# A change to a kernel

A Trainium2 kernel in Tile. Each change is traced through the code before it is run; then its result is given, and at the end why.

## The inputs

From the reference program:

~~~python
D_MODEL = 1024
BATCH = 1
SEQ = 1024
DEPTH = 1
D_MIX = D_MODEL
ATTN_HEADS = 4
QK_NOPE_DIM = 128
QK_ROPE_DIM = 64
QK_HEAD_DIM = QK_NOPE_DIM + QK_ROPE_DIM
V_HEAD_DIM = 128
ATTN_WIDTH = ATTN_HEADS * V_HEAD_DIM
Q_LORA_RANK = 256
KV_LORA_RANK = 128
ROPE_THETA = 10000.0
Q_BLOCK = 128
LRU_WIDTH = D_MIX - ATTN_WIDTH
LRU_HEADS = 4
LRU_BLOCK = LRU_WIDTH // LRU_HEADS
CONV_WIDTH = 4
LRU_C = 8.0
IN_SPLITS = [Q_LORA_RANK,
             Q_LORA_RANK + KV_LORA_RANK,
             Q_LORA_RANK + KV_LORA_RANK + QK_ROPE_DIM,
             Q_LORA_RANK + KV_LORA_RANK + QK_ROPE_DIM + LRU_WIDTH]
IN_PROJ_WIDTH = Q_LORA_RANK + KV_LORA_RANK + QK_ROPE_DIM + 2 * LRU_WIDTH
N_GROUPS = 4
EXPERTS_PER_GROUP = 8
N_EXPERTS = N_GROUPS * EXPERTS_PER_GROUP
TOP_K = 2
D_FF_EXPERT = 256
MOE_BLOCK = 128
EPS = 1e-6
kernel_name = 'hymba_mla_rglru_hmoe_adaln_layer'
~~~

## The kernel

This version passes the check below. Parts that the changes do not touch are left out, as marked.

~~~python
import numpy as np
from contextlib import ExitStack
import concourse.bass as bass
import concourse.tile as tile
from concourse import mybir
from concourse._compat import with_exitstack
from concourse.masks import make_identity
F32 = mybir.dt.float32
F32R = mybir.dt.float32r
BF = mybir.dt.bfloat16
I32 = mybir.dt.int32
U32 = mybir.dt.uint32
AF = mybir.ActivationFunctionType
OP = mybir.AluOpType
AX = mybir.AxisListType
PSUM = bass.MemoryType.PSUM
DRAM = bass.MemoryType.DRAM
D = 1024
S = 1024
NT = 8
H = 4
NE = 32
FF = 256
NBLK = 36
NX = 2
NHALF = 12
EPS = 1e-6
NEG = -1.0e30
TWO_PI = 6.283185307179586
COLS = [("c", 8), ("n1g", 8), ("qa", 2), ("kva", 1), ("cw", 16), ("cb", 4), ("ba", 4), ("bx", 4),
        ("lam", 4), ("gq", 1), ("gk", 1), ("ao", 4), ("lo", 4), ("bada", 16), ("n2g", 8)]
COFF = {}
_o = 0
# ... lines 34 to 36 left out
NCOL = _o
ROWS = [("gqp", 64), ("gkp", 64), ("freq", 32), ("br", 36)]
ROFF = {}
# ... lines 40 to 43 left out
NROW = _o
FT = [("kl", 0), ("ql", 0), ("ql", 1), ("kr", 0), ("xl", 0), ("xl", 1), ("xl", 2), ("xl", 3),
      ("gl", 0), ("gl", 1), ("gl", 2), ("gl", 3)]
CAP = [128] * 7 + [96] * 7 + [64] * 2 + [32] * 16
EXTRA = {2: [128, 96], 3: [128, 32], 4: [64]}
EBASE = {2: 0, 3: 2, 4: 4}
NST = 5
NOV = NST + 32
PAIR = [[(7 + i, 0, 0, 3), (16 + i, 0, 3, 1)] for i in range(7)]
FULL = {p: [(p, 0, 0, 4)] for p in range(7)}
TAIL2 = [(2, 2, 0, 3), (23, 0, 3, 1)]
MIX = [(3, 2, 0, 1), (24, 0, 1, 1), (4, 1, 2, 2)]
DUO = [(14, 0, 0, 2), (15, 0, 2, 2)]
SMALL = [[(25 + j, 0, j, 1) for j in range(4)], [(29 + j, 0, j, 1) for j in range(3)]]
UNITS = [FULL[0], FULL[1], PAIR[0], PAIR[1], FULL[2], [(2, 1, 0, 4)], TAIL2, PAIR[2], FULL[3], [(3, 1, 0, 4)], FULL[4], MIX,
         SMALL[0], PAIR[3], FULL[5], PAIR[4], DUO, SMALL[1], PAIR[5], PAIR[6], FULL[6]]
ORDER = [g[0] for u in UNITS for g in u if g[1] == 0]
LEAD = 5
OPT = {
    "ph": [
        {"tags": {"pp": "A", "pt": "C", "pg": "C", "pkv": "C", "pq": "C", "pm": "D", "pm2": "E", "pmc": "E", "pc": "E",
                  "pk": "E", "ptq": "E", "ptk": "E", "ptk2": "E"}, "n": {"A": 3, "C": 2, "D": 1, "E": 2}},
        {"tags": {"pS": "A", "ptP": "C", "po": "D", "pkv": "E", "pq": "E", "ptq": "E", "ptk": "E", "ptk2": "E", "pc2": "E"},
         "n": {"A": 3, "C": 2, "D": 1, "E": 2}},
        {"tags": {"pL": "A", "pA": "A", "ptab": "D", "pth": "E", "pr": "E", "ppos": "E", "pbr": "E", "pc2": "E"},
         "n": {"A": 4, "D": 1, "E": 3}},
        {"tags": {"pgu": "A", "py": "B", "py1": "B", "pxe": "C", "pht": "E", "pcn": "E", "pP": "E", "pT": "E", "psort": "E",
                  "pto": "E"}, "n": {"A": 2, "B": 2, "C": 2, "E": 2}},
    ],
    "P": "V", "in_lo": "V", "xc_lo": "V", "lk_lo": "G", "wk_lo": "G", "ii": "G", "g1": "G", "h2": "G", "hi": "VS",
    "pt": "VS", "gl0": 6, "ovn": 1, "fly": 4, "lo": "VVVV", "ptc": "SV", "lw": 1, "sqL": "G",
}
FCOL = {"ql": 0, "kl": 256, "kr": 384, "xl": 448, "gl": 960}
def drain(g):
    for _ in g:
        pass
def merge(*gs):
    live = [[iter(g), n, 0] for g, n in gs]
    while live:
        m = min(live, key=lambda r: (r[2] + 1) / r[1])
        try:
            next(m[0])
            m[2] += 1
        except StopIteration:
            live.remove(m)
@with_exitstack
def layer(ctx, tc, A, out, dbg=None, stop=None):
    nc = tc.nc
    V, SC, G, T, SY = nc.vector, nc.scalar, nc.gpsimd, nc.tensor, nc.sync
    const = ctx.enter_context(tc.tile_pool(name="const", bufs=1))
    big = ctx.enter_context(tc.tile_pool(name="big", bufs=1))
    c2 = ctx.enter_context(tc.tile_pool(name="c2", bufs=1))
    smc = ctx.enter_context(tc.tile_pool(name="smc", bufs=4))
    stage = ctx.enter_context(ExitStack())
    sm = stage.enter_context(tc.tile_pool(name="sm1", bufs=4))
    dram = ctx.enter_context(tc.tile_pool(name="dram", bufs=1, space=DRAM))
    def blk(name, dt=F32):
        return big.tile([128, 1024], dt, name=name, tag="b", bufs=NBLK)
    def half(name, dt=F32):
        return big.tile([128, 512], dt, name=name, tag="h", bufs=NHALF)
    EN = {"V": V, "S": SC, "G": G}
    cur = {}
    def phase(n):
        if "st" in cur:
            cur["st"].close()
        cur["st"] = ctx.enter_context(ExitStack())
        cur["ps"] = cur["st"].enter_context(tc.tile_pool(name=f"ps{n}", bufs=1, space=PSUM))
        cur["n"] = n
    def bank(name):
        ph = OPT["ph"][cur["n"]]
        tg = ph["tags"][name]
        return cur["ps"].tile([128, 512], F32, name=name, tag=tg, bufs=ph["n"][tg])
    def copy(o, i, who):
        if who == "S":
            SC.activation(o, i, AF.Copy)
        else:
            V.tensor_copy(o, i)
    def xtile(name):
        return big.tile([128, 1024], F32, name=name, tag="x", bufs=NX)
    def dump(name, ap):
        if dbg is not None and name in dbg:
            SY.dma_start(dbg[name], ap)
    def rsq(o, ss, mul, eps, shape):
        x = smc.tile(shape, F32, name="rs_x")
        V.tensor_scalar(x, ss, mul, eps, op0=OP.mult, op1=OP.add)
        yield
        i = smc.tile(shape, I32, name="rs_i")
        V.tensor_scalar(i, x.bitcast(I32), 1, None, op0=OP.logical_shift_right)
        yield
        y = smc.tile(shape, F32, name="rs_y")
        V.tensor_scalar(y.bitcast(I32), i, -1, 0x5F3759DF, op0=OP.mult, op1=OP.add)
        yield
        t = smc.tile(shape, F32, name="rs_t")
        for it in range(3):
# ... lines 138 to 142 left out
            yield
    def split(src, hi, lo, scale=None, eng=None):
        if scale is None:
            SC.activation(hi, src, AF.Copy)
            (eng or V).tensor_sub(lo, src, hi)
        else:
            SC.activation(hi, src, AF.Copy, scale=scale)
            V.scalar_tensor_tensor(lo, src, scale, hi, op0=OP.mult, op1=OP.subtract)
    def mm3(o, lhi, llo, rhi, rlo, first, last):
        T.matmul(o, lhi, rhi, start=first, stop=False)
        T.matmul(o, lhi, rlo, start=False, stop=False)
        T.matmul(o, llo, rhi, start=False, stop=last)
    def t3(ap, t):
        return ap.rearrange("p (t f) -> p t f", t=t)
    phase(0)
    col = const.tile([128, NCOL], F32, name="col")
    SC.dma_start(col, A["cols"])
    xs = {}
    def load_x(hf):
        for t in range(hf * 4, hf * 4 + 4):
            xs[t] = blk("xt")
            SY.dma_start(xs[t], A["x"][t * 128:(t + 1) * 128, :])
    wraw, wsp, gws = {}, {}, {}
    def load_in(i):
        if i >= len(FT):
            return
        kind, j = FT[i]
        M = 64 if kind == "kr" else 128
        f0 = FCOL[kind] + j * 128
        w = blk("win")
        v = t3(w, 8)[:, :, :M]
        SY.dma_start(v, A["w_in"][:, f0:f0 + M].rearrange("(k p) f -> p k f", p=128))
        wraw[i] = v
    def load_gate(j):
        g = half("gw")
        for c, nm in enumerate(("wa", "wx")):
            SY.dma_start(g[:, c * 128:c * 128 + 128], A["lru_" + nm][j])
        hl = half("gws", F32R)
        split(g[:, :256], hl[:, :256], hl[:, 256:])
        for c, nm in enumerate(("wa", "wx")):
            gws[j, nm] = hl[:, c * 128:c * 128 + 128], hl[:, 256 + c * 128:384 + c * 128]
    def split_in(i):
        if i >= len(FT):
            return
        M = 64 if FT[i][0] == "kr" else 128
        w = wraw.pop(i)
        wh, wl = (t3(blk(n, F32R), 8)[:, :, :M] for n in ("winh", "winl"))
        split(w, wh, wl, eng=EN[OPT["in_lo"]])
        wsp[i] = (wh, wl)
# ... lines 192 to 205 left out
    row = const.tile([128, NROW], F32, name="row")
    SC.dma_start(row, bass.AP(tensor=A["rows"].tensor, offset=A["rows"].offset, ap=[[0, 128], [1, NROW]]))
    pos_i = const.tile([128, NT], I32, name="pos_i")
    SC.dma_start(pos_i, A["pos_c"])
    def C(n, j=None):
        o, w = COFF[n]
        return col[:, o:o + w] if j is None else col[:, o + j:o + j + 1]
    def RW(n):
        o, w = ROFF[n]
        return row[:, o:o + w]
    ident = const.tile([128, 128], F32, name="ident")
    make_identity(nc, ident)
    dif = const.tile([128, 256], I32, name="dif")
    G.iota(dif, pattern=[[1, 256]], base=0, channel_multiplier=-1)
    iota = const.tile([128, 128], F32, name="iota")
    G.iota(iota, pattern=[[1, 128]], base=0, channel_multiplier=0, allow_small_or_imprecise_dtypes=True)
    tokc = const.tile([128, NT + 1], F32, name="tokc")
    G.iota(tokc, pattern=[[128, NT + 1]], base=0, channel_multiplier=1, allow_small_or_imprecise_dtypes=True)
    tokm = const.tile([128, NT], F32, name="tokm")
    V.tensor_scalar(tokm, tokc[:, :NT], -float(S), None, op0=OP.add)
    identb = const.tile([128, 128], BF, name="identb")
    V.tensor_copy(identb, ident)
    ones_f = const.tile([128, 128], F32, name="ones_f")
    V.memset(ones_f, 1.0)
    ones_c = ones_f[:, 0:1]
    ones_b = const.tile([128, 128], BF, name="ones_b")
    V.memset(ones_b, 1.0)
    mask = const.tile([128, 256], BF, name="mask")
    V.tensor_scalar(mask, dif, 0.0, NEG, op0=OP.is_gt, op1=OP.mult)
    keyc = const.tile([128, 32], F32, name="keyc")
    V.tensor_scalar(keyc, iota[:, :32], -1.0, 31.0, op0=OP.mult, op1=OP.add)
    V.tensor_scalar(keyc[:, 0:1], iota[:, 0:1], 400000.0, None, op0=OP.add)
    V.tensor_scalar(keyc[:, 1:2], iota[:, 0:1], 200000.0, None, op0=OP.add)
    tri = const.tile([128, 128], BF, name="tri")
    V.tensor_scalar(tri, dif[:, :128], 0.0, None, op0=OP.is_gt)
    cs = const.tile([128, 8], F32, name="cs")
    SC.activation(cs, C("c"), AF.Silu)
    cs32 = const.tile([128, 8, 32], F32, name="cs32")
    V.tensor_copy(cs32, cs[:, :, None].to_broadcast([128, 8, 32]))
    ss8 = const.tile([128, NT], F32, name="ss8")
    ssx = const.tile([128, NT, 2], F32, name="ssx")
    iv8 = const.tile([128, NT], F32, name="iv8")
    xT = [None] * 8
    def stats(hf):
        hs = slice(hf * 4, hf * 4 + 4)
        for t in range(hf * 4, hf * 4 + 4):
            for a in range(2):
                SC.activation(half("sq"), xs[t][:, a * 512:a * 512 + 512], AF.Square, accum_out=ssx[:, t, a:a + 1])
        V.tensor_add(ss8[:, hs], ssx[:, hs, 0], ssx[:, hs, 1])
        drain(rsq(iv8[:, hs], ss8[:, hs], 1.0 / D, EPS, [128, 4]))
        for t in range(hf * 4, hf * 4 + 4):
            V.tensor_scalar(xs[t], xs[t], iv8[:, t:t + 1], None, op0=OP.mult)
    def turn(hf):
        for k in range(8):
            pt = bank("pt")
            for j in range(4):
                T.transpose(pt[:, j * 128:(j + 1) * 128], xs[hf * 4 + j][:, k * 128:(k + 1) * 128], ident)
            xT[k] = half("xT")
            if hf:
                lift(k, pt, hf)
            else:
                copy(xT[k], pt, OPT["pt"][k % 2])
# ... lines 268 to 272 left out
    def rotary():
        posf = const.tile([128, NT], F32, name="posf")
# ... lines 275 to 280 left out
        MAG = 12582912.0
# ... lines 282 to 286 left out
        def trunc(v, bits):
            m, e = np.frexp(v)
            return float(np.ldexp(np.floor(m * 2.0 ** bits) / 2.0 ** bits, e))
# ... lines 290 to 295 left out
        PI = 3.1415925
# ... lines 297 to 313 left out
    sp4 = const.tile([128, 4], F32, name="sp4")
    lx, le, ld, l2, lp = (const.tile([128, 4], F32, name=n) for n in ("lx", "le", "ld", "l2", "lp"))
    V.scalar_tensor_tensor(lx, C("lam"), -1.0, C("lam"), op0=OP.mult, op1=OP.max)
    SC.activation(le, lx, AF.Exp, scale=-1.0)
    V.tensor_scalar(ld, le, 2.0, None, op0=OP.add)
# ... lines 319 to 327 left out
    V.scalar_tensor_tensor(lp, lp, 2.0, lx, op0=OP.mult, op1=OP.add)
    V.tensor_scalar(sp4, lp, 4.0, None, op0=OP.mult)
    sp8 = const.tile([128, 4], F32, name="sp8")
# ... lines 331 to 341 left out
    modc = const.tile([128, 16], F32, name="modc")
    V.tensor_add(modc, pm2[:, :16], C("bada"))
    sh1 = modc[:, 0:8]
    sc1 = const.tile([128, 8], F32, name="sc1")
    V.scalar_tensor_tensor(sc1, modc[:, 8:16], 1.0, C("n1g"), op0=OP.add, op1=OP.mult)
    hTh, hTl = [blk("hTh", F32R) for _ in range(8)], [blk("hTl", F32R) for _ in range(8)]
    def lift(k, src, hf):
        ns = slice(hf * 512, hf * 512 + 512)
        SC.activation(xT[k], src, AF.Identity, scale=sc1[:, k:k + 1], bias=sh1[:, k:k + 1])
        copy(hTh[k][:, ns], xT[k], OPT["hi"][k % 2])
        EN[OPT["lo"][k % 4]].tensor_sub(hTl[k][:, ns], xT[k], hTh[k][:, ns])
    for k in range(8):
        lift(k, xT[k], 0)
    mod_d = dram.tile([6144], F32, name="mod_d")
    mc = {g: const.tile([128, 16], F32, name=f"mc{g}") for g in (1, 2)}
# ... lines 357 to 384 left out
    r_q = const.tile([128, NT], F32, name="r_q")
    ssr = const.tile([128, NT], F32, name="ssr")
    krr = t3(half("krr"), NT)
    hold = {}
    def rope(dst, src, n, nm, t0, tmp):
        a, b = tabs[nm]
        V.tensor_mul(dst, src, a[:, t0:t0 + n])
        V.tensor_mul(tmp[:, :, 0:32], src[:, :, 32:64], b[:, t0:t0 + n, 0:32])
        V.tensor_mul(tmp[:, :, 32:64], src[:, :, 0:32], b[:, t0:t0 + n, 32:64])
        V.tensor_add(dst, dst, tmp)
    def project(i, n):
        M = 64 if FT[i][0] == "kr" else 128
        wh, wl = wsp[i]
        pp = hold[i] = bank("pp")
        for k in range(8):
            mm3(pp[:M], wh[:, k], wl[:, k], hTh[k][:, NS[n]], hTl[k][:, NS[n]], k == 0, k == 7)
            if k % 4 == 3:
                yield
    NS = [slice(0, 512), slice(512, 1024)]
# ... lines 404 to 408 left out
        xr, xc, hi, lo = hold["conv"]
# ... lines 410 to 421 left out
    def gate_mm(j):
        for nm in ("wa", "wx"):
            hi, lo = gws.pop((j, nm))
            gt = gts[j, nm] = blk("gt_" + nm)
            for n in range(2):
                pg = bank("pg")
                mm3(pg, hi, lo, xch[j][:, NS[n]], xcl[j][:, NS[n]], True, True)
                SC.activation(gt[:, NS[n]], pg, AF.Sigmoid, bias=C("ba" if nm == "wa" else "bx", j))
# ... lines 430 to 451 left out
    ssq = const.tile([128, 3, NT], F32, name="ssq")
    r_k = const.tile([128, NT], F32, name="r_k")
    latk = []
    def sq_cols(pp, n, j):
        sq = half("sqq")
        SC.activation(sq, pp, AF.Square)
        pc = bank("pc")
        for t in range(4):
            T.matmul(pc[:, t:t + 1], sq[:, t * 128:(t + 1) * 128], ones_c, start=True, stop=True)
        V.tensor_copy(ssq[:, j, n * 4:n * 4 + 4], pc[:, :4])
    def lat_q(i, n):
        j = FT[i][1]
        pp = hold.pop(i)
        if n == 0:
            lq[j] = blk("latq")
        SC.activation(lq[j][:, NS[n]], pp, AF.Copy, scale=C("qa", j))
        sq_cols(pp, n, j)
        if (j, n) == (1, 1):
            V.tensor_add(ssq[:, 0], ssq[:, 0], ssq[:, 1])
            drain(rsq(r_q, ssq[:, 0], 1.0 / 256, EPS, [128, NT]))
            latq.extend([lq[0], lq[1]])
    def lat_k(i, n):
        pp = hold.pop(i)
        if n == 0:
            lq["k"] = blk("latkh", F32R), blk("latkl", F32R)
        lkh, lkl = lq["k"]
        split(pp, lkh[:, NS[n]], lkl[:, NS[n]], scale=C("kva", 0))
        sq_cols(pp, n, 2)
        if n == 1:
            latk.extend([lkh, lkl])
            drain(rsq(r_k, ssq[:, 2], 1.0 / 128, EPS, [128, NT]))
# ... lines 483 to 497 left out
    def gelu(i, n):
        j = FT[i][1]
        pp = hold.pop(i)
        ge = half("gelu")
        SC.activation(ge, pp, AF.Gelu_apprx_tanh)
        V.tensor_mul(lru[j][:, NS[n]], lru[j][:, NS[n]], ge)
        if j == 0:
            SC.activation(sqL[:, NS[n]], lru[j][:, NS[n]], AF.Square)
        else:
            SC.activation(ge, lru[j][:, NS[n]], AF.Square)
            EN[OPT["sqL"]].tensor_add(sqL[:, NS[n]], sqL[:, NS[n]], ge)
    def evac(i, n):
        {"kl": lat_k, "ql": lat_q, "kr": k_rope, "xl": conv, "gl": gelu}[FT[i][0]](i, n)
    gg = const.tile([128, 1], F32, name="gg")
    V.tensor_mul(gg, C("gq"), C("gk"))
    wq = sm.tile([128, 2, 768], F32, name="wq", bufs=1)
# ... lines 514 to 522 left out
    rst = big.tile([128, 1024], BF, name="rst", tag="h", bufs=NHALF)
    rcap = big.tile([128, 1024], BF, name="rcap", tag="h", bufs=NHALF)
    rsti = blk("rsti", I32)
    SY.dma_start(rsti, bass.AP(tensor=A["pos_r"].tensor, offset=A["pos_r"].offset, ap=[[0, 128], [1, S]]))
# ... lines 527 to 534 left out
    V.tensor_scalar(rst, rsti, 0, None, op0=OP.is_equal)
# ... lines 536 to 558 left out
    sqL = blk("sqL")
    SCALE = 192.0 ** -0.5
    attn = [None] * 4
    sqA = None
    def prep(h, P):
# ... lines 564 to 582 left out
        ssk = sm.tile([128, NT], F32, name="ssk")
        V.tensor_reduce(ssk, t3(sq, NT), op=OP.add, axis=AX.X)
# ... lines 585 to 587 left out
        ik = sm.tile([128, NT], F32, name="ik")
# ... lines 589 to 595 left out
        ssh = sm.tile([128, NT], F32, name="ssh")
        Q = {}
        qst = {}
        def q_mm(t0):
# ... lines 600 to 604 left out
            qn = sm.tile([128, 2, 128], F32, name="qn", bufs=2)
            SC.activation(qn, pq[:, :, :128], AF.Copy)
            sqh = sm.tile([128, 2, 192], F32, name="sqh2", bufs=1)
            SC.activation(sqh, pq, AF.Square)
            qp = sm.tile([128, 2, 128], F32, name="qp", bufs=2)
            tm = sm.tile([128, 2, 64], F32, name="qtmp", bufs=1)
# ... lines 611 to 652 left out
        sq_ = sm.tile([128, NT], F32, name="scq", bufs=2)
        r2 = sm.tile([128, NT], F32, name="r2")
# ... lines 655 to 659 left out
        V.scalar_tensor_tensor(sq_, sq_, SCALE, r_q, op0=OP.mult, op1=OP.mult)
        yield
        nsq = sm.tile([128, NT], F32, name="nscq", bufs=2)
        V.tensor_scalar(nsq, sq_, -1.0, None, op0=OP.mult)
        P.update(scq=sq_, nscq=nsq)
    NPREP = 4 + 2 + 12 + 1 + 8 + 4 + 2 + 12 + 1
    def scores(P, i):
# ... lines 667 to 669 left out
        W = max(256, (i + 1) * 128)
# ... lines 671 to 676 left out
        mx = sm.tile([128, 2], F32, name="mx")
# ... lines 678 to 693 left out
        nb = sm.tile([128, 1], F32, name="nb")
        m1 = mx[:, 1:2] if len(ch) == 2 else mx[:, 0:1]
        V.tensor_scalar(nb, mx[:, 0:1], m1, P["nscq"][:, i:i + 1], op0=OP.max, op1=OP.mult)
        l = sm.tile([128, 2], F32, name="l")
# ... lines 698 to 702 left out
    def probs(i, PT):
        Pt, l, nch = hold.pop(("P", i))
        rl = sm.tile([128, 1], F32, name="rl")
# ... lines 706 to 721 left out
    def new_pt(g):
        return [blk("PT").rearrange("p (j q) -> p j q", j=4) for _ in range(0, 2 * (g + 1), 4)]
    def values(h, P, g, PT):
# ... lines 725 to 737 left out
        else:
            sq = sm.tile([128, 256], F32, name="sqa", bufs=2)
# ... lines 740 to 742 left out
    def attention(h, P, done=None):
# ... lines 744 to 746 left out
        PT = {}
# ... lines 748 to 758 left out
    def gl_steps():
        for i in range(8, 12):
            load_in(i + 2)
            split_in(i + 1)
            for n in range(2):
                yield from project(i, n)
                evac(i, n)
                yield
    P = {}
    gl = gl_steps()
    for _ in range(OPT["gl0"]):
# ... lines 770 to 788 left out
    def mod_row(nm, i):
        mrow[nm] = blk("m_" + nm)
        SY.dma_start(mrow[nm], bass.AP(tensor=mod_d.tensor, offset=mod_d.offset + i * 1024, ap=[[0, 128], [1, 1024]]))
    mod_row("g1", 2)
    mA, mL = [None] * 4, [None] * 4
    def out_w(fs):
        raws = []
        for f in fs:
            w = blk("wo")
            SY.dma_start(w, A["w_out"][f * 128:(f + 1) * 128, :])
            raws.append(w)
        for f, w in zip(fs, raws):
            woh[f], wol[f] = blk("woh", F32R), blk("wol", F32R)
            EN[OPT["g1"]].tensor_mul(w, w, mrow["g1"])
            split(w, woh[f], wol[f], scale=C("ao", f) if f < 4 else C("lo", f - 4))
            yield
    def out_l():
        for g in range(4):
            mL[g] = blk("mLh", F32R), blk("mLl", F32R)
        for j in range(4):
            for g in range(4):
                gs = slice(g * 256, g * 256 + 256)
                split(lru[j][:, gs], mL[g][0][:, j * 256:j * 256 + 256], mL[g][1][:, j * 256:j * 256 + 256])
                yield
    ivL = c2.tile([128, NT], F32, name="ivL")
    ivA = c2.tile([128, NT], F32, name="ivA")
    ss2 = c2.tile([128, NT, 2], F32, name="ss2")
    def norms(iv, sq, ts):
        n = len(ts)
        pc = bank("pc2")
        for t in ts:
            T.matmul(pc[:, t:t + 1], sq[:, t * 128:(t + 1) * 128], ones_c, start=True, stop=True)
        drain(rsq(iv[:, ts[0]:ts[0] + n], pc[:, ts[0]:ts[0] + n], 1.0 / 512, EPS, [128, n]))
    def out_a(g):
        mA[g] = blk("mAh", F32R), blk("mAl", F32R)
        split(attn[g], mA[g][0], mA[g][1])
        norms(ivA, sqA, [2 * g, 2 * g + 1])
    def chain(*gs):
        for g in gs:
            yield from g
    for h in range(H):
        Pn = {}
        if h + 1 < H:
            merge((attention(h, P), 50), (prep(h + 1, Pn), NPREP))
        else:
            norms(ivL, sqL, list(range(NT)))
            merge((attention(h, P, out_a), 50), (chain(out_w([4, 5, 6, 7]), out_l()), 22))
        P = Pn
    if stop == "attn":
        for h in range(H):
            for g in range(4):
                if dbg is not None:
                    SY.dma_start(dbg[f"attn{h}"][:, g * 256:g * 256 + 256], attn[g][:, h * 256:h * 256 + 256])
        return
    stage.close()
    phase(2)
    sm = stage.enter_context(tc.tile_pool(name="sm2", bufs=2))
    for nm, i in (("sh2", 3), ("sc2", 4), ("g2", 5)):
        mod_row(nm, i)
    G2 = blk("G2")
    SY.dma_start(G2, bass.AP(tensor=A["norm2_g"].tensor, offset=A["norm2_g"].offset, ap=[[0, 128], [1, 1024]]))
    V.scalar_tensor_tensor(G2, mrow["sc2"], 1.0, G2, op0=OP.add, op1=OP.mult)
    h2_d = dram.tile([S, D], F32, name="h2_d")
    NXE = 2
    xe = [blk("xe") for _ in range(NXE)]
    for t in xe:
        G.memset(t, 0.0)
    SY.dma_start(out[S:S + 128, :], xe[0])
    wr = t3(half("wr")[:, :288], 8)
    SY.dma_start(wr, A["w_r"])
    wrg = c2.tile([128, 8, 36], F32, name="wrg")
    gc = c2.tile([128, 8], F32, name="gc")
# ... lines 861 to 867 left out
    brow = c2.tile([128, 36], F32, name="brow")
    V.tensor_add(brow, pbr[:, :36], RW("br"))
    drain(out_w([0, 1, 2, 3]))
    slot = c2.tile([128, NT, 2], F32, name="slot")
    M1 = c2.tile([128, NT, 32], F32, name="M1")
    M2 = c2.tile([128, NT, 32], F32, name="M2")
    macc = c2.tile([128, 32], BF, name="macc")
    V.memset(macc, 0.0)
    lpad = c2.tile([128, 2, 8], F32, name="lpad")
    V.memset(lpad, -3.0e38)
    rec = c2.tile([128, NT, 2, 2], F32, name="rec")
    ptab = bank("ptab")[:, :64]
    St = [dict() for _ in range(NT)]
    def w_mm(t, n):
# ... lines 882 to 898 left out
    def norm2(t):
        w = [sm.tile([128, 1], F32, name=f"nv{i}", bufs=2) for i in range(5)]
        V.tensor_add(w[0], ss2[:, t, 0:1], ss2[:, t, 1:2])
        V.tensor_scalar(w[0], w[0], 1.0 / D, EPS, op0=OP.mult, op1=OP.add)
        V.tensor_scalar(w[1].bitcast(I32), w[0].bitcast(I32), 1, None, op0=OP.logical_shift_right)
        V.tensor_scalar(w[2].bitcast(I32), w[1].bitcast(I32), -1, 0x5F3759DF, op0=OP.mult, op1=OP.add)
        for i, (c, a) in enumerate(((3.0, -0.5), (3.0, -0.5), (3.0, -0.5))):
            V.scalar_tensor_tensor(w[3], w[2], w[0], w[2], op0=OP.mult, op1=OP.mult)
            V.tensor_scalar(w[3], w[3], -0.5, 1.5, op0=OP.mult, op1=OP.add)
            V.tensor_mul(w[2] if i < 2 else w[4], w[3], w[2])
        St[t]["iv"] = w[4]
    def h2_rows(t):
        x1 = St[t]["x"]
        tsl = slice(t * 128, t * 128 + 128)
        G.dma_start(out[tsl, :], x1)
        h2 = sm.tile([128, D], F32, name="h2", bufs=2)
        V.scalar_tensor_tensor(h2, x1, St[t]["iv"], G2, op0=OP.mult, op1=OP.mult)
        EN[OPT["h2"]].tensor_add(h2, h2, mrow["sh2"])
        SY.dma_start(h2_d[tsl, :], h2)
    def x1_t(t):
        x1 = St[t]["x"]
        xT = [half("x1T") for _ in range(2)]
        for a in range(2):
            pt = bank("pth")
            for b in range(4):
                k = a * 4 + b
                T.transpose(pt[:, b * 128:(b + 1) * 128], x1[:, k * 128:(k + 1) * 128], ident)
            SC.activation(xT[a], pt, AF.Copy)
        St[t]["x1T"] = xT
    def router(t):
        xT = St[t].pop("x1T")
        pr = bank("pr")
        for k in range(8):
            T.matmul(pr[:, :36], xT[k // 4][:, (k % 4) * 128:(k % 4) * 128 + 128], wrg[:, k], start=(k == 0), stop=(k == 7))
        St[t]["pr"] = pr
    def route(t):
        pr = St[t].pop("pr")
        L = sm.tile([128, 36], F32, name="L", bufs=2)
# ... lines 937 to 941 left out
        g8 = sm.tile([128, 8], F32, name="g8", bufs=2)
        V.max(g8, lp8)
        yield
        gi = sm.tile([128, 8], U32, name="gi", bufs=2)
        V.max_index(gi, g8, lp8)
        ng = sm.tile([128, 1], F32, name="ng")
        V.tensor_scalar(ng, g8[:, 0:1], -1.0, None, op0=OP.mult)
        ge = sm.tile([128, 4], F32, name="gex")
        gp = sm.tile([128, 1], F32, name="gp")
        SC.activation(ge, L[:, :4], AF.Exp, bias=ng, accum_out=gp)
        yield
        gf = sm.tile([128, 1], F32, name="gf")
        V.tensor_copy(gf, gi[:, 0:1])
        yield
        oh = sm.tile([128, 4], F32, name="oh")
        V.tensor_scalar(oh, iota[:, :4], gf, None, op0=OP.is_equal)
        yield
        sel = sm.tile([128, 4, 8], F32, name="sel", bufs=2)
# ... lines 960 to 962 left out
        el = sm.tile([128, 8], F32, name="el", bufs=2)
        V.tensor_reduce(el, sel.rearrange("p g e -> p e g"), op=OP.add, axis=AX.X)
        yield
        e8 = sm.tile([128, 8], F32, name="e8", bufs=2)
        V.max(e8, el)
        yield
        ei = sm.tile([128, 8], U32, name="ei", bufs=2)
        V.max_index(ei, e8, el)
        d = sm.tile([128, 1], F32, name="d")
        SC.activation(d, e8[:, 0:1], AF.Exp, scale=-1.0, bias=e8[:, 1:2])
        yield
        ef = sm.tile([128, 2], F32, name="ef")
        V.tensor_copy(ef, ei[:, 0:2])
        yield
        V.scalar_tensor_tensor(ef, gf.to_broadcast([128, 2]), 8.0, ef, op0=OP.mult, op1=OP.add)
# ... lines 978 to 981 left out
        mb = sm.tile([128, 32], BF, name="mb", bufs=2)
        V.tensor_add(mb, M1[:, t], M2[:, t])
        w1 = sm.tile([128, 1], F32, name="w1")
        V.tensor_scalar(w1, d, 1.0, None, op0=OP.add)
# ... lines 986 to 994 left out
    def places(t):
# ... lines 996 to 1000 left out
        scr = sm.tile([128, 32], F32, name="scr", bufs=2)
# ... lines 1002 to 1006 left out
        for c, Mx in ((0, M1), (1, M2)):
            oh = sm.tile([128, 128], F32, name="ohs", bufs=2)
            V.tensor_scalar(oh, iota, slot[:, t, c:c + 1], None, op0=OP.is_equal)
            rh = sm.tile([128, 2, 32], F32, name="rhs", bufs=2)
            V.tensor_mul(rh, Mx[:, t][:, None, :].to_broadcast([128, 2, 32]),
                         rec[:, t, c][:, :, None].to_broadcast([128, 2, 32]))
            T.matmul(ptab, oh, rh.rearrange("p c e -> p (c e)"), start=(t == 0 and c == 0), stop=(t == NT - 1 and c == 1))
    W = {}
    fly = []
    def load(rows, queue=None):
        ws = []
        for b in range(6):
            w = blk("ew")
            i = SY.dma_start(w, A["w_e"][rows, b * 1024:(b + 1) * 1024]).ins
            if queue is not None:
                if len(queue) >= OPT["fly"]:
                    tc.add_manual_dep(i, queue[-OPT["fly"]].name,
                                      mybir.DependencyInfo(mybir.DependencyClass.Sync, mybir.DependencyReason.DATA),
                                      reason="few loads in flight")
                queue.append(i)
            ws.append(w)
        return ws
    def load_p(p):
        if p < 2:
            W[p] = load(slice(p * 128, p * 128 + 128), fly)
        else:
            permi = hold["permi"]
            r = nc.values_load(permi[0:1, p:p + 1], engines=[mybir.EngineType.SP], min_val=0, max_val=31,
                               skip_runtime_bounds_check_because="a permutation")
            W[p] = load(bass.ds(r * 128, 128), fly)
    def head(t):
        x1_t(t)
        router(t)
        norm2(t)
    def tail(t):
        drain(route(t))
        places(t)
    for t in range(NT):
# ... lines 1045 to 1051 left out
        if t in (4, 6):
            load_p(t // 2 - 2)
    head(NT - 1)
    tail(NT - 2)
    h2_rows(NT - 1)
    tail(NT - 1)
    stage.close()
    sm = stage.enter_context(tc.tile_pool(name="sm3", bufs=2))
    trash = tokc[:, NT:NT + 1]
    tk0 = c2.tile([128, 2], I32, name="tk0")
    V.tensor_scalar(tk0, ptab[:, 0:2], trash, None, op0=OP.add)
    tb = c2.tile([128, 64], F32, name="tb")
    V.tensor_copy(tb, ptab)
    phase(3)
    nx = [0]
    def gather(idx):
        x = xe[nx[0] % NXE]
        nx[0] += 1
        G.indirect_dma_start(out=x[:idx.shape[0]], out_offset=None, in_=h2_d,
                             in_offset=bass.IndirectOffsetOnAxis(ap=idx, axis=0), bounds_check=S - 1, oob_is_err=False)
        return x
    xrow = {0: gather(tk0[:, 0:1]), 1: gather(tk0[:, 1:2])}
    pcn = bank("pcn")
    T.matmul(pcn[:, :32], ones_b, macc, start=True, stop=True)
    keyr = c2.tile([128, 32], F32, name="keyr")
    V.scalar_tensor_tensor(keyr, pcn[:, :32], 32.0, keyc, op0=OP.mult, op1=OP.add)
    scr = c2.tile([32, 32], F32, name="scr32")
    kcol = c2.tile([32, 1], F32, name="kcol")
    V.scalar_tensor_tensor(scr, keyr[:32], 1.0, ident[:32, :32], op0=OP.mult, op1=OP.mult, accum_out=kcol)
    rank = c2.tile([32, 1], F32, name="rank")
    V.scalar_tensor_tensor(scr, keyr[:32], kcol, ones_f[:32, :32], op0=OP.is_gt, op1=OP.mult, accum_out=rank)
    R = c2.tile([32, 32], F32, name="R")
    V.tensor_scalar(R, iota[:32, :32], rank, None, op0=OP.is_equal)
    pP = bank("pP")
    T.matmul(pP[0:1, :32], tokc[:32, 0:1], R, start=True, stop=True)
    permi = c2.tile([1, 32], I32, name="permi")
    hold["permi"] = permi
# ... lines 1089 to 1092 left out
    tT = c2.tile([32, 256], F32, name="tT")
    V.tensor_copy(tT, pT[:32, :256])
    pS_ = bank("psort")
    for c in range(2):
        T.matmul(pS_[:, c * 32:c * 32 + 32], tT[:, c * 128:c * 128 + 128], R, start=True, stop=True)
    tki = c2.tile([128, 32], I32, name="tki")
    V.tensor_scalar(tki, pS_[:, :32], trash, None, op0=OP.add)
    tkw = c2.tile([128, 32], F32, name="tkw")
    V.tensor_copy(tkw, pS_[:, 32:64])
    pki = c2.tile([128, 12], I32, name="pki")
    pkw = c2.tile([128, 12], F32, name="pkw")
    V.memset(pki, 2.0 * S)
    V.memset(pkw, 0.0)
    for d, b in ((pki, tki), (pkw, tkw)):
        V.tensor_copy(d[:96, 0:7], b[:96, 7:14])
        V.tensor_copy(d[96:, 0:7], b[:32, 16:23])
        for a in range(2):
            V.tensor_copy(d[a * 64:a * 64 + 64, 9:10], b[:64, 14 + a:15 + a])
        for j in range(4):
            n = 2 if j < 3 else 1
            V.tensor_copy(d[32 * j:32 * j + 32, 10:10 + n], b[:32, 25 + j:26 + j + 4 * (n - 1):4])
    def pack_late():
        for d, b, o in ((pki, tki, toi), (pkw, tkw, tow)):
            V.tensor_copy(d[:96, 7:8], o[:96, 1:2])
            V.tensor_copy(d[96:, 7:8], b[:32, 23:24])
            V.tensor_copy(d[:32, 8:9], o[:32, 3:4])
            V.tensor_copy(d[32:64, 8:9], b[:32, 24:25])
            V.tensor_copy(d[64:, 8:9], o[:64, 4:5])
    tow = c2.tile([128, NOV], F32, name="tow")
    toi = c2.tile([128, NOV], I32, name="toi")
    nit = c2.tile([1, 1], I32, name="nit")
    item = c2.tile([1, 32], I32, name="item")
    def overflow_tables():
        NN = [128, NT, 32]
        big_ = t3(sm.tile([128, 1024], F32, name="ov", bufs=2), 32)
        rk = c2.tile([128, 32], F32, name="rk")
        V.tensor_tensor(big_, keyr[:, None, :].to_broadcast([128, 32, 32]), keyr[:, :, None].to_broadcast([128, 32, 32]),
                        op=OP.is_gt)
        V.tensor_reduce(rk, big_, op=OP.add, axis=AX.X)
        def steps(r, start, at, shape, name):
            o = c2.tile(shape, F32, name=name)
            V.tensor_scalar(o, r, float(at[0][0]) - 0.5, float(at[0][1]), op0=OP.is_gt, op1=OP.mult)
            for p, d in at[1:]:
                q = sm.tile(shape, F32, name="st_" + name, bufs=1)
                V.tensor_scalar(q, r, float(p) - 0.5, float(d), op0=OP.is_gt, op1=OP.mult)
                V.tensor_add(o, o, q)
            if start:
                V.tensor_scalar(o, o, float(start), None, op0=OP.add)
            return o
        def jumps(f):
            return f(0), [(p, f(p) - f(p - 1)) for p in range(1, 32) if f(p) != f(p - 1)]
        z, at = jumps(lambda p: CAP[p] + sum(EXTRA.get(p, [])))
        full = steps(rk, z, at, [128, 32], "full")
        V.scalar_tensor_tensor(full, full, -1.0, pcn[:, :32], op0=OP.mult, op1=OP.add)
        ci = c2.tile([128, 32], I32, name="ci")
        V.tensor_scalar(ci, full, 0.0, 127.0, op0=OP.max, op1=OP.add)
        V.tensor_scalar(ci, ci, 7, None, op0=OP.logical_shift_right)
        nov = c2.tile([128, 32], F32, name="nov")
        V.tensor_copy(nov, ci)
        inc = c2.tile([128, 32], F32, name="inc")
        V.tensor_tensor_scan(inc, nov, nov, 0.0, OP.add, OP.bypass)
        exb = c2.tile([128, 32], F32, name="exb")
        V.scalar_tensor_tensor(exb, inc, float(NST), nov, op0=OP.add, op1=OP.subtract)
# ... lines 1156 to 1158 left out
        itf = c2.tile([128, 32], F32, name="itf")
        V.tensor_reduce(itf, big_, op=OP.add, axis=AX.X)
# ... lines 1161 to 1163 left out
        for nm, r in (("rkt", rk), ("ext", exb)):
            o = c2.tile([128, NT, 2], F32, name=nm)
# ... lines 1166 to 1170 left out
        SH = [128, NT, 2]
        z, at = jumps(lambda p: CAP[p])
        off = steps(rkt, z, at, SH, "cap")
        V.tensor_sub(off, slot, off)
        z, at = jumps(lambda p: sum(EXTRA.get(p, [])))
        more = steps(rkt, z, at, SH, "more")
        z, at = jumps(lambda p: EBASE.get(p, 0))
        eba = steps(rkt, z, at, SH, "eba")
        si = c2.tile(SH, I32, name="si")
        neg = c2.tile(SH, F32, name="neg")
        V.tensor_scalar(neg, off, 0.0, -256.0, op0=OP.is_lt, op1=OP.mult)
        ge = c2.tile(SH, F32, name="ge_")
        V.tensor_tensor(ge, off, more, op=OP.is_ge)
        V.tensor_mul(more, more, ge)
        V.tensor_sub(off, off, more)
        V.tensor_scalar(off, off, 0.0, None, op0=OP.max)
        V.tensor_copy(si, off)
        V.tensor_scalar(si, si, 7, None, op0=OP.logical_shift_right)
        m = c2.tile(SH, F32, name="m_")
        V.tensor_copy(m, si)
        pf = c2.tile(SH, F32, name="pf")
# ... lines 1192 to 1199 left out
        for c in range(2):
            oh = t3(sm.tile([128, 1024], F32, name="ov", bufs=2), NT)
            V.tensor_tensor(oh, iota[:, None, :].to_broadcast([128, NT, 128]), pf[:, :, c:c + 1].to_broadcast([128, NT, 128]),
                            op=OP.is_equal)
            ob = blk("obo")
            bo = t3(ob[:, 640:640 + NT * NOV], NT)
            V.tensor_tensor(bo, iota[:, None, :NOV].to_broadcast([128, NT, NOV]),
                            ext[:, :, c:c + 1].to_broadcast([128, NT, NOV]), op=OP.is_equal)
            rh = ob[:, :NT * 2 * NOV].rearrange("p (t a e) -> p t a e", t=NT, a=2)
            V.tensor_tensor(rh, bo[:, :, None, :].to_broadcast([128, NT, 2, NOV]),
                            rec[:, :, c, :, None].to_broadcast([128, NT, 2, NOV]), op=OP.mult)
            for t in range(NT):
                T.matmul(pto, oh[:, t], rh[:, t].rearrange("p a e -> p (a e)"), start=(t == 0 and c == 0),
                         stop=(t == NT - 1 and c == 1))
        V.tensor_scalar(toi, pto[:, :NOV], trash, None, op0=OP.add)
        V.tensor_copy(tow, pto[:, NOV:])
    def xpose(x):
        xT = [half("xeT") for _ in range(2)]
        for a in range(2):
            pt = bank("pxe")
            for b in range(4):
                k = a * 4 + b
                T.transpose(pt[:, b * 128:(b + 1) * 128], x[:, k * 128:(k + 1) * 128], ident)
            if a == 0:
                SC.activation(xT[a], pt, AF.Copy)
            else:
                V.tensor_copy(xT[a], pt)
        return xT
    def act(pg, wcol):
        n = wcol.shape[0]
        sg = half("sg")[:n, :256]
        SC.activation(sg, pg[:n, :256], AF.Silu)
        hid = half("hid")[:, :256]
        V.scalar_tensor_tensor(hid[:n], sg, wcol, pg[:n, 256:], op0=OP.mult, op1=OP.mult)
        return hid[:n]
    def hid_t(hid):
        n = hid.shape[0]
        pt = bank("pht")
        for a in range(2):
            T.transpose(pt[:, a * 128:a * 128 + n], hid[:, a * 128:(a + 1) * 128], ident[:n, :n])
        hT = half("hT")[:, :256]
        SC.activation(t3(hT, 2)[:, :, :n], t3(pt[:, :256], 2)[:, :, :n], AF.Copy)
        return hT
    def parts(u):
        for p, _, a, n in u:
            for o, m in {4: [(0, 4)], 3: [(0, 2), (2, 1)], 2: [(0, 2)], 1: [(0, 1)]}[n]:
                yield W[p], slice((a + o) * 32, (a + o + m) * 32)
    def gate_up(u, xT, mid=None):
        pg = bank("pgu")
        for k in range(8):
            if k == 4 and mid:
                mid()
            for w, r in parts(u):
                c = (k % 4) * 128
                T.matmul(pg[r], xT[k // 4][:, c + r.start:c + r.stop], w[k // 2][:, NS[k % 2]], start=(k == 0), stop=(k == 7),
                         skip_group_check=True)
        return pg
    def down(u, hT, scat):
        y = sm.tile([128, D], F32, name="y", bufs=2)
        py = [bank("py"), bank("py1")]
        rows = max(a + n for _, _, a, n in u) * 32
        for a in range(2):
            for n in range(2):
                for w, r in parts(u):
                    T.matmul(py[n][r], hT[:, a * 128 + r.start:a * 128 + r.stop], w[4 + a][:, NS[n]], start=(a == 0),
                             stop=(a == 1), skip_group_check=True)
        for n in range(2):
            V.tensor_mul(y[:rows, NS[n]], py[n][:rows], mrow["g2"][:rows, NS[n]])
        for r0, idx in scat:
            G.indirect_dma_start(out=out, out_offset=bass.IndirectOffsetOnAxis(ap=idx, axis=0),
                                 in_=y[r0:r0 + idx.shape[0]], in_offset=None, compute_op=OP.add)
    def column(p, m):
        if m:
            c = EBASE[p] + m - 1
            return toi[:, c:c + 1], tow[:, c:c + 1]
        return tki[:, p:p + 1], tkw[:, p:p + 1]
    def plan(u):
        scat = [(a * 32, column(p, m)[0][:n * 32]) for p, m, a, n in u]
        if len(u) == 1:
            i, w = column(*u[0][:2])
        else:
            c = (PAIR + [TAIL2, MIX, DUO] + SMALL).index(u)
            i, w = pki[:, c:c + 1], pkw[:, c:c + 1]
        n = max(a + n for _, _, a, n in u) * 32
        return i[:n], w[:n], scat
    for p in ORDER[2:LEAD]:
        load_p(p)
    nl = LEAD
    X = {0: xpose(xrow.pop(0))}
    for n, u in enumerate(UNITS):
        for g in u:
            if g[1] == 0 and nl < len(ORDER):
                load_p(ORDER[nl])
                nl += 1
        if n == OPT["ovn"]:
            overflow_tables()
            pack_late()
        if n + 2 < len(UNITS):
            xrow[n + 2] = gather(plan(UNITS[n + 2])[0])
        _, wcol, scat = plan(u)
        pg = gate_up(u, X.pop(n), lambda: n + 1 < len(UNITS) and X.update({n + 1: xpose(xrow.pop(n + 1))}))
        hid = act(pg, wcol)
        hT = hid_t(hid)
        down(u, hT, scat)
    nv = nc.values_load(nit[0:1, 0:1], min_val=0, max_val=31, skip_runtime_bounds_check_because="a sum of tokens")
    with tc.If(nv > 0):
        with tc.For_i(0, nv, 1) as it:
            ixc = sm.tile([128, 1], I32, name="ixc", bufs=1)
            wc = sm.tile([128, 1], F32, name="wc", bufs=1)
            ec = sm.tile([1, 1], I32, name="ec", bufs=1)
# ... lines 1310 to 1312 left out
            r = nc.values_load(ec[0:1, 0:1], engines=[mybir.EngineType.SP], min_val=0, max_val=31,
                               skip_runtime_bounds_check_because="an expert")
            W["late"] = load(bass.ds(r * 128, 128))
            u = [("late", 0, 0, 4)]
            hid = act(gate_up(u, xpose(gather(ixc))), wc)
            down(u, hid_t(hid), [(0, ixc)])
    stage.close()
def lay_out(inputs):
    a = {k: np.asarray(v) for k, v in inputs.items()}
    f = {k: v[0] for k, v in a.items() if k not in ("c",)}
    colv = lambda v, n: np.ascontiguousarray(v.reshape(n, 128).T)
    cw = f["conv_w"].reshape(4, 4, 128).transpose(2, 1, 0).reshape(128, 16)
    parts = {
        "c": colv(a["c"][0], 8), "n1g": colv(f["norm1_g"], 8), "qa": colv(f["q_a_norm"], 2),
        "kva": colv(f["kv_a_norm"], 1), "cw": cw, "cb": colv(f["conv_b"], 4), "ba": colv(f["lru_ba"], 4),
        "bx": colv(f["lru_bx"], 4), "lam": colv(f["lru_lambda"], 4), "gq": colv(f["q_norm"][:128], 1),
        "gk": colv(f["k_norm"][:128], 1), "ao": colv(f["attn_out_norm"], 4), "lo": colv(f["lru_out_norm"], 4),
        "bada": colv(f["b_ada"][:2048], 16), "n2g": colv(f["norm2_g"], 8),
    }
# ... lines 1332 to 1335 left out
    we = np.concatenate([
        np.concatenate([f["w_gate"].reshape(NE, 8, 128, FF), f["w_up"].reshape(NE, 8, 128, FF)], axis=3)
        .transpose(0, 2, 1, 3).reshape(NE, 128, 4096),
        f["w_down"].reshape(NE, 2, 128, D).transpose(0, 2, 1, 3).reshape(NE, 128, 2048)], axis=2).reshape(NE * 128, 6144)
    wr = np.concatenate([f["w_router_group"], f["w_router_expert"]], axis=1)
    return {
        "x": f["x"], "pos_c": f["positions"].reshape(NT, 128).T, "pos_r": f["positions"], "cols": cols, "rows": rows,
        "w_ada": f["w_ada"], "b_ada": f["b_ada"], "w_in": f["w_in"], "w_q_b": f["w_q_b"], "w_kv_b": f["w_kv_b"],
        "lru_wa": f["lru_wa"], "lru_wx": f["lru_wx"], "w_out": f["w_out"], "norm2_g": f["norm2_g"],
        "w_r": wr.reshape(8, 128, 36).transpose(1, 0, 2), "w_e": we,
    }
def kernel(**inputs):
    import concourse.bacc as _bacc
    from concourse.bass_utils import run_bass_kernel_spmd as _run
    nc = _bacc.Bacc("TRN2", target_bir_lowering=False, num_devices=1)
    arrays, args = {}, {}
    for name, a in lay_out(inputs).items():
        a = np.ascontiguousarray(a)
        arrays["in_" + name] = a
        args[name] = nc.dram_tensor("in_" + name, a.shape, mybir.dt.from_np(a.dtype), kind="ExternalInput").ap()
    o = nc.dram_tensor("out_0", (S + 128, D), F32, kind="ExternalOutput").ap()
    with tile.TileContext(nc, schedule_with_timeline_sim=True) as tc:
        layer(tc, args, o)
    r = _run(nc, [arrays], core_ids=[0])
    return r.results[0]["out_0"][:S].reshape(1, S, D)
~~~

## The check

Each version is built for the chip and then run in the instruction-level simulator with its race detector on. The run must end, and the outputs must be finite and agree with the reference within bounds. A version can fail by a data race, a semaphore race, a deadlock, NaN or inf, wrong values, a read of memory that it has not written, or a refusal by the build. The simulator fills memory that was never written with NaN and refuses most reads of bytes that still belong to an earlier tile. Tile gives a tile its slot at its first write; tiles of one tag take their slots in the order in which the code first writes them, while other ready work may be reordered; a deadlock over slots is found when the kernel is built.

## Change 1, to the kernel above

~~~diff
--- before.py
+++ after.py
@@ -44,21 +44,22 @@
 NROW = _o
 FT = [("kl", 0), ("ql", 0), ("ql", 1), ("kr", 0), ("xl", 0), ("xl", 1), ("xl", 2), ("xl", 3),
       ("gl", 0), ("gl", 1), ("gl", 2), ("gl", 3)]
-CAP = [128] * 7 + [96] * 7 + [64] * 2 + [32] * 16
-EXTRA = {2: [128, 96], 3: [128, 32], 4: [64]}
-EBASE = {2: 0, 3: 2, 4: 4}
+NF = 5
+CAP = [128] * 10 + [96] * 6 + [64] + [32] * 15
+EXTRA = {5: [128, 96], 6: [128, 32], 7: [64]}
+EBASE = {5: 0, 6: 2, 7: 4}
 NST = 5
 NOV = NST + 32
-PAIR = [[(7 + i, 0, 0, 3), (16 + i, 0, 3, 1)] for i in range(7)]
-FULL = {p: [(p, 0, 0, 4)] for p in range(7)}
-TAIL2 = [(2, 2, 0, 3), (23, 0, 3, 1)]
-MIX = [(3, 2, 0, 1), (24, 0, 1, 1), (4, 1, 2, 2)]
-DUO = [(14, 0, 0, 2), (15, 0, 2, 2)]
-SMALL = [[(25 + j, 0, j, 1) for j in range(4)], [(29 + j, 0, j, 1) for j in range(3)]]
-UNITS = [FULL[0], FULL[1], PAIR[0], PAIR[1], FULL[2], [(2, 1, 0, 4)], TAIL2, PAIR[2], FULL[3], [(3, 1, 0, 4)], FULL[4], MIX,
-         SMALL[0], PAIR[3], FULL[5], PAIR[4], DUO, SMALL[1], PAIR[5], PAIR[6], FULL[6]]
-ORDER = [g[0] for u in UNITS for g in u if g[1] == 0]
-LEAD = 5
+FULL = {p: [(p, 0, 0, 4)] for p in range(10)}
+PAIR = [[(10 + i, 0, 0, 3), (17 + i, 0, 3, 1)] for i in range(6)]
+TAIL2 = [(5, 2, 0, 3), (23, 0, 3, 1)]
+MIX = [(6, 2, 0, 1), (24, 0, 1, 1), (7, 1, 2, 2)]
+TRIO = [(16, 0, 0, 2), (25, 0, 2, 1), (26, 0, 3, 1)]
+SMALL = [[(27 + j, 0, j, 1) for j in range(4)], [(31, 0, 0, 1)]]
+MULTI = PAIR + [TAIL2, MIX, TRIO, SMALL[0]]
+UNITS = [FULL[0], FULL[1], FULL[2], FULL[3], FULL[4], PAIR[0], PAIR[1], FULL[5], [(5, 1, 0, 4)], TAIL2, PAIR[2], FULL[6],
+         [(6, 1, 0, 4)], FULL[7], MIX, SMALL[0], PAIR[3], FULL[8], PAIR[4], TRIO, SMALL[1], PAIR[5], FULL[9]]
+LEAD = 10
 OPT = {
     "ph": [
         {"tags": {"pp": "A", "pt": "C", "pg": "C", "pkv": "C", "pq": "C", "pm": "D", "pm2": "E", "pmc": "E", "pc": "E",
@@ -71,7 +72,7 @@
                   "pto": "E"}, "n": {"A": 2, "B": 2, "C": 2, "E": 2}},
     ],
     "P": "V", "in_lo": "V", "xc_lo": "V", "lk_lo": "G", "wk_lo": "G", "ii": "G", "g1": "G", "h2": "G", "hi": "VS",
-    "pt": "VS", "gl0": 6, "ovn": 1, "fly": 4, "lo": "VVVV", "ptc": "SV", "lw": 1, "sqL": "G",
+    "pt": "VS", "gl0": 6, "ovn": 5, "fly": 4, "lo": "VVVV", "ptc": "SV", "lw": 1, "sqL": "G",
 }
 FCOL = {"ql": 0, "kl": 256, "kr": 384, "xl": 448, "gl": 960}
 def drain(g):
@@ -234,8 +235,8 @@
     V.tensor_scalar(mask, dif, 0.0, NEG, op0=OP.is_gt, op1=OP.mult)
     keyc = const.tile([128, 32], F32, name="keyc")
     V.tensor_scalar(keyc, iota[:, :32], -1.0, 31.0, op0=OP.mult, op1=OP.add)
-    V.tensor_scalar(keyc[:, 0:1], iota[:, 0:1], 400000.0, None, op0=OP.add)
-    V.tensor_scalar(keyc[:, 1:2], iota[:, 0:1], 200000.0, None, op0=OP.add)
+    for p in range(NF):
+        V.tensor_scalar(keyc[:, p:p + 1], iota[:, 0:1], 100000.0 * (NF - p), None, op0=OP.add)
     tri = const.tile([128, 128], BF, name="tri")
     V.tensor_scalar(tri, dif[:, :128], 0.0, None, op0=OP.is_gt)
     cs = const.tile([128, 8], F32, name="cs")
@@ -850,10 +851,6 @@
     V.scalar_tensor_tensor(G2, mrow["sc2"], 1.0, G2, op0=OP.add, op1=OP.mult)
     h2_d = dram.tile([S, D], F32, name="h2_d")
     NXE = 2
-    xe = [blk("xe") for _ in range(NXE)]
-    for t in xe:
-        G.memset(t, 0.0)
-    SY.dma_start(out[S:S + 128, :], xe[0])
     wr = t3(half("wr")[:, :288], 8)
     SY.dma_start(wr, A["w_r"])
     wrg = c2.tile([128, 8, 36], F32, name="wrg")
@@ -1027,7 +1024,7 @@
             ws.append(w)
         return ws
     def load_p(p):
-        if p < 2:
+        if p < NF:
             W[p] = load(slice(p * 128, p * 128 + 128), fly)
         else:
             permi = hold["permi"]
@@ -1054,12 +1051,17 @@
     head(NT - 1)
     tail(NT - 2)
     h2_rows(NT - 1)
+    for p in range(2, NF):
+        load_p(p)
     tail(NT - 1)
+    xe = [xtile("xe") for _ in range(NXE)]
+    for t in xe:
+        G.memset(t, 0.0)
     stage.close()
     sm = stage.enter_context(tc.tile_pool(name="sm3", bufs=2))
     trash = tokc[:, NT:NT + 1]
-    tk0 = c2.tile([128, 2], I32, name="tk0")
-    V.tensor_scalar(tk0, ptab[:, 0:2], trash, None, op0=OP.add)
+    tk0 = c2.tile([128, NF], I32, name="tk0")
+    V.tensor_scalar(tk0, ptab[:, 0:NF], trash, None, op0=OP.add)
     tb = c2.tile([128, 64], F32, name="tb")
     V.tensor_copy(tb, ptab)
     phase(3)
@@ -1099,27 +1101,23 @@
     V.tensor_scalar(tki, pS_[:, :32], trash, None, op0=OP.add)
     tkw = c2.tile([128, 32], F32, name="tkw")
     V.tensor_copy(tkw, pS_[:, 32:64])
-    pki = c2.tile([128, 12], I32, name="pki")
-    pkw = c2.tile([128, 12], F32, name="pkw")
-    V.memset(pki, 2.0 * S)
-    V.memset(pkw, 0.0)
-    for d, b in ((pki, tki), (pkw, tkw)):
-        V.tensor_copy(d[:96, 0:7], b[:96, 7:14])
-        V.tensor_copy(d[96:, 0:7], b[:32, 16:23])
-        for a in range(2):
-            V.tensor_copy(d[a * 64:a * 64 + 64, 9:10], b[:64, 14 + a:15 + a])
-        for j in range(4):
-            n = 2 if j < 3 else 1
-            V.tensor_copy(d[32 * j:32 * j + 32, 10:10 + n], b[:32, 25 + j:26 + j + 4 * (n - 1):4])
-    def pack_late():
+    pki = c2.tile([128, len(MULTI)], I32, name="pki")
+    pkw = c2.tile([128, len(MULTI)], F32, name="pkw")
+    def pack(late):
         for d, b, o in ((pki, tki, toi), (pkw, tkw, tow)):
-            V.tensor_copy(d[:96, 7:8], o[:96, 1:2])
-            V.tensor_copy(d[96:, 7:8], b[:32, 23:24])
-            V.tensor_copy(d[:32, 8:9], o[:32, 3:4])
-            V.tensor_copy(d[32:64, 8:9], b[:32, 24:25])
-            V.tensor_copy(d[64:, 8:9], o[:64, 4:5])
+            if not late:
+                n = len(PAIR)
+                (p, _, _, _), (q, _, _, _) = PAIR[0]
+                V.tensor_copy(d[:96, :n], b[:96, p:p + n])
+                V.tensor_copy(d[96:, :n], b[:32, q:q + n])
+            for c, u in enumerate(MULTI[len(PAIR):], len(PAIR)):
+                if late == any(g[1] for g in u):
+                    for p, m, a, n in u:
+                        x, k = (o, EBASE[p] + m - 1) if m else (b, p)
+                        V.tensor_copy(d[32 * a:32 * (a + n), c:c + 1], x[:32 * n, k:k + 1])
     tow = c2.tile([128, NOV], F32, name="tow")
     toi = c2.tile([128, NOV], I32, name="toi")
+    pack(False)
     nit = c2.tile([1, 1], I32, name="nit")
     item = c2.tile([1, 32], I32, name="item")
     def overflow_tables():
@@ -1267,8 +1265,11 @@
             V.tensor_mul(y[:rows, NS[n]], py[n][:rows], mrow["g2"][:rows, NS[n]])
         for r0, idx in scat:
             G.indirect_dma_start(out=out, out_offset=bass.IndirectOffsetOnAxis(ap=idx, axis=0),
-                                 in_=y[r0:r0 + idx.shape[0]], in_offset=None, compute_op=OP.add)
+                                 in_=y[r0:r0 + idx.shape[0]], in_offset=None, compute_op=OP.add,
+                                 bounds_check=S - 1, oob_is_err=False)
     def column(p, m):
+        if p < NF:
+            return tk0[:, p:p + 1], tkw[:, p:p + 1]
         if m:
             c = EBASE[p] + m - 1
             return toi[:, c:c + 1], tow[:, c:c + 1]
@@ -1278,22 +1279,23 @@
         if len(u) == 1:
             i, w = column(*u[0][:2])
         else:
-            c = (PAIR + [TAIL2, MIX, DUO] + SMALL).index(u)
+            c = MULTI.index(u)
             i, w = pki[:, c:c + 1], pkw[:, c:c + 1]
         n = max(a + n for _, _, a, n in u) * 32
         return i[:n], w[:n], scat
-    for p in ORDER[2:LEAD]:
+    order = [g[0] for u in UNITS for g in u if g[1] == 0]
+    for p in order[NF:LEAD]:
         load_p(p)
     nl = LEAD
     X = {0: xpose(xrow.pop(0))}
     for n, u in enumerate(UNITS):
         for g in u:
-            if g[1] == 0 and nl < len(ORDER):
-                load_p(ORDER[nl])
+            if g[1] == 0 and nl < len(order):
+                load_p(order[nl])
                 nl += 1
         if n == OPT["ovn"]:
             overflow_tables()
-            pack_late()
+            pack(True)
         if n + 2 < len(UNITS):
             xrow[n + 2] = gather(plan(UNITS[n + 2])[0])
         _, wcol, scat = plan(u)
@@ -1353,8 +1355,8 @@
         a = np.ascontiguousarray(a)
         arrays["in_" + name] = a
         args[name] = nc.dram_tensor("in_" + name, a.shape, mybir.dt.from_np(a.dtype), kind="ExternalInput").ap()
-    o = nc.dram_tensor("out_0", (S + 128, D), F32, kind="ExternalOutput").ap()
+    o = nc.dram_tensor("out_0", (S, D), F32, kind="ExternalOutput").ap()
     with tile.TileContext(nc, schedule_with_timeline_sim=True) as tc:
         layer(tc, args, o)
     r = _run(nc, [arrays], core_ids=[0])
-    return r.results[0]["out_0"][:S].reshape(1, S, D)
+    return r.results[0]["out_0"].reshape(1, S, D)
~~~

### Trace

1. The diff, hunk by hunk.
- Tables: `NF = 5`, new `CAP`, `EXTRA`, `EBASE`, `MULTI` (10 units), `UNITS` (23), `LEAD` 5 to 10.
- `"ovn"` 1 to 5.
- `keyc`: five pinned keys.
- The two `blk("xe")` tiles (tag "b") and the zero store to `out[S:S + 128]` go.
- `load_p` is static for `p < NF`.
- `load_p(2..4)` comes before `tail(NT - 1)`; `xe` moves to tag "x" (2 slots); `tk0` is 5 wide.
- `pack(late)` replaces the memsets, copies and `pack_late`.
- The scatter gets `bounds_check=S - 1`; `column` reads `tk0`.
- The loop uses `order`.
- `out` is `(S, D)`.

2. Do the tables agree? `CAP` has 10 + 6 + 1 + 15 = 32 entries. `order` is 0,1,2,3,4,10,17,11,18,5,23,12,19,6,7,24,27,28,29,30,13,20,8,14,21,16,25,26,31,15,22,9: each position once. Quadrant counts match `CAP`: 10..15 take 3, 16 takes 2, 17..31 take 1. The extras: (5,1) 128 rows in column 0, (5,2) 96 in column 1, (6,1) 128 in column 2, (6,2) 32 in column 3, (7,1) 64 in column 4. Five columns, equal to `NST = 5`.

3. Keys. Pinned keys run 500000 down to 100000. The largest unpinned key is below 1024·32 + 31 = 32799, and a pinned key gains at most 32768, under the 100000 gap. Experts 0..4 get ranks 0..4, so `ptab[:, 0:NF]` and `tkw[:, p]` name the same expert. All values are below 2^24 and exact.

4. `pack`. With `late` false, the pair copies fill columns 0..5 from `b[:96, 10:16]` and `b[:32, 17:23]`. TRIO fills column 8 (partitions 0-63, 64-95, 96-127) and SMALL[0] column 9. With `late` true, TAIL2 fills column 6 and MIX column 7 (0-31, 32-63, 64-127). All 128 rows of all ten columns are written, so the removed memsets leave no hole. SMALL[1] has one member and reads `tki[:32, 31]` through `column`.

5. Timing of the overflow tables. `plan(UNITS[n + 2])` first needs `toi` for unit 8, at n = 6. Column 6 is needed at n = 7 and column 7 at n = 12. `overflow_tables()` and `pack(True)` are traced at n = 5, ahead of all three reads.

6. Trash rows. An empty slot has index 1024 + partition. The scatter now skips anything above 1023 through `bounds_check=S - 1, oob_is_err=False`, so the smaller `out` is not overrun. The gather skips the same rows, which `G.memset(t, 0.0)` has already written.

7. Tag "x". `xe` takes both slots after `tail(NT - 1)`. Another user of `xtile` would sit in `w_mm`, which is left out. The printed readers of `St[t]["x"]`, `x1_t` and `h2_rows`, all come before the memsets in the code, so the slots can free.

8. Tag "b", 36 slots. `load` takes six `blk("ew")` per expert, so at most 36 / 6 = 6 experts are resident. `mrow["g2"]` is a `blk` read in every `down`, so it holds one slot to the end: 35 remain, five whole experts plus five blocks. An expert's blocks 0..3 free after its last `gate_up`, blocks 4..5 after its last `down`. Tiles of the tag get slots in code order.

9. The early loads. Experts 0..4 need 30 slots. During `tail(7)` the routing tiles may still be live, but those free without needing any expert, so the loads only wait. After phase 2, 30 + `g2` = 31 fit.

10. Code order of "b" first writes. Before the loop: `order[0..9]`. Trip n = 0 adds `order[10]`, n = 1 [11], n = 2 [12], n = 3 [13], n = 4 [14]. Trip n = 5 is PAIR[0] with two members, adding [15] and [16]. Then `overflow_tables()` writes `ob = blk("obo")` twice. The first `obo` therefore follows 17 experts, 102 `ew` tiles. It is write number 103 of this sequence.

11. How many slots can free without `obo`? `toi` is written from `pto`, which needs the matmuls on `rh`, a view of `obo`. Units 0..7 do not read `toi`. Suppose all of them run to the end. That frees experts 0,1,2,3,4,10,17,11,18: 54 tiles. Expert 5 (`order[9]`) does not free: `parts` reads `W[5]` again in unit 8 `(5, 1, 0, 4)` and in TAIL2, and unit 8 gathers through `toi[:, 0:1]` and scales by `tow`.

12. The count. With 35 slots and 54 releases, at most 89 tiles are ever written: `order[0..13]` (84 tiles) and five blocks of `order[14]`. Write 103 needs 68 releases. Can later units supply the missing 14 by reordering? Experts resident then are 5, 23, 12, 19, 6 and part of 7. Unit 10 (experts 12, 19) does not read `toi`. Its gather, however, writes `xe[nx % 2]`, which is `xe[0]`, the same tile that the gather of unit 8 writes earlier in the code. That write-after-write edge puts it behind unit 8's gather, which waits for `toi`. Even granting unit 10, it frees 12 tiles, giving 66 releases and 101 writes. Expert 23 sits in TAIL2, and experts 6 and 7 have extra units; each needs `toi`. The total stays short of 68.

13. The cycle. `obo` waits for the slots of `order[14..16]`, written before it in code order. Those wait for expert 5 to free. Expert 5 waits for unit 8, unit 8 for `toi`, and `toi` for `obo`. Counting all 36 slots as free would give 90 writes, still short, so the finding does not rest on left-out lines; any unseen live "b" tile only lowers the count.

14. The passing version under the same count. There `obo` followed `order[0..6]`, 42 tiles, with `g2` and two `xe` held, leaving 33 slots. Write 43 needed 10 releases, and units 0 and 1 gave 12 without `toi`. The count agrees with that version passing and shows that `LEAD = 10` with `"ovn": 5` is what breaks it.

15. Remaining places. `tk0` grows by 12 bytes and `pki`, `pkw` shrink; pool sizes are unchanged. PSUM tags are unchanged, and `ptab` is read on VectorE before `phase(3)`. Whether the data exceed the new capacities depends on the overflow loop, partly left out, and is never reached if the build stops.

16. Weighing. Index tables, packing, trash handling and the "x" tag close. The slot cycle on tag "b" holds on every schedule, since it follows from the code order of first writes and the 36 slots. It should be found when the kernel is built, before any simulation. The forecast is a deadlock over slots: `obo` can never receive one.

Verdict before the run: it deadlocks (chance of passing: 5 in 100).

### Result

The version deadlocked.

~~~text
DeadlockException: Deadlock detected!
Tile ew_5905 (needed by I-5906, InstDMACopy from kernel.py::1017) is waiting for a slot of tag 'b' of pool 'big' (bufs=36); all of that tag's slots are held by ew_5632, ew_5634, ew_5647, ew_5649, ew_5662, ew_5664, ew_5677, ew_5679, ew_5684, ew_5686, ew_5688, ew_5690, ew_5692, ew_5694, ew_5713, ew_5715, ew_5717, ew_5719, ew_5721, ew_5723, ew_5775, ew_5777, ew_5779, ew_5781, ew_5783, ew_5785, ew_5837, ew_5839, ew_5841, ew_5843, ew_5845, ew_5847, ew_5899, ew_5901, ew_5903, m_g2_4106.
If the tiles on a line above must be live at the same time, raise bufs= for their tag or give some of them another tag.
  line 1359, in kernel: with tile.TileContext(nc, schedule_with_timeline_sim=True) as tc:
~~~

## Trying a fix

Step 13 found this cycle. The message shows it on tag 'b' of 'big': m_g2_4106 and 35 ew tiles, with ew_5905 waiting ahead of obo. A repair must take obo out of the 36-slot queue; the two "ov" slots already have its size.

~~~diff
--- before.py
+++ after.py
@@ -1200,5 +1200,5 @@
             V.tensor_tensor(oh, iota[:, None, :].to_broadcast([128, NT, 128]), pf[:, :, c:c + 1].to_broadcast([128, NT, 128]),
                             op=OP.is_equal)
-            ob = blk("obo")
+            ob = sm.tile([128, 1024], F32, name="ov", bufs=2)
             bo = t3(ob[:, 640:640 + NT * NOV], NT)
             V.tensor_tensor(bo, iota[:, None, :NOV].to_broadcast([128, NT, NOV]),
~~~

The overflow tables then need no slot of tag "b", so toi can be written while the expert loads wait, and LEAD and "ovn" stay. Tag "ov" keeps two slots of 4096 bytes, so no space is added. Each pass takes one for oh and one for ob, freed by its matmuls; big_ is read earlier in the printed code. The risks are a left-out late reader of big_ and a value or bounds fault hidden until now. Chance of passing: 80 in 100.

The patched version passed the check.

The run confirms that with `ob` out of tag "b" the build finds a schedule and the outputs agree; the patched version was not run on a chip. The patch cures the fault and gives up no line of the change. What it costs is a shared pair of "ov" slots, so `oh` of the second pass must wait for a tile of that tag to free. The late reader of `big_` that the forecast feared, a guess at left-out lines, blocked nothing. Two sentences of the try say too much. The message shows a shorter stall than the cycle of step 13, as told below. Taking `obo` out of the tag is one repair, not the only possible one: first writing it before the deep run of loads would also shorten the queue ahead of it, but that was not run.

## Why change 1 failed

The deciding rule comes from the check: tiles of one tag are first written in the order in which the code writes them. An `obo` in tag "b" therefore stands behind every `ew` tile traced before it.

The listed `ew` tiles fall into groups of 2, 2, 2, 2, 6, 6, 6, 6 and 3. They are likely blocks 4 and 5 of experts 10, 17, 11 and 18, all of 5, 23, 12 and 19, and three blocks of 6. The waiting tile is then write 82, after 30 + 16 = 46 releases, so units 5 and 6 ran `gate_up` but not `down`. Likely their `pht` waits behind `pto` in tag "E", and the first write of `pto` needs `obo`.

Before the change the same line was protected by a short queue: the 10 releases that it needed could come from unit 0 (6) and unit 1's `gate_up` (4).

On a chip. The build stops while the instructions are being ordered, so no program exists and nothing reaches a chip.

The trace in hindsight. Steps 10 to 12 decided it: 68 releases needed, at most 66. Their 89 writes and 54 releases are valid bounds; the message fits 81 and 46.

Step 13, "Those wait for expert 5 to free", names a longer loop. The stall comes earlier, at the fourth block of `order[13]`, likely through `pht` behind `pto`, which step 15 did not weigh.

Step 14, "units 0 and 1 gave 12 without `toi`", is likely too generous: unit 1's `down` also waits behind `pto`, so 6 + 4 = 10, exactly the need. The line that allocates `pto` is left out.

Step 7 rested on the left-out `w_mm`. The patched version passed, which settles it and step 15's doubt about capacity, for the checked data only. The trace named no second fault, and none showed.

To carry over. When a change deepens a prefetch or moves a helper later in the loop, number the helper's tile in its tag's code order and count the releases possible without it. Include work held up behind it through other tags, PSUM tags among them.
